# A change to a kernel

A Trainium2 kernel in Tile. Each change is traced through the code before it is run; then its result is given, and at the end why.

## The inputs

From the reference program:

~~~python
D_MODEL = 1024
BATCH = 1
SEQ = 512
DEPTH = 2
HEAD_DIM = 64
D_MIX = D_MODEL
N_MIXERS = 4
N_GROUP_HEADS = D_MIX // (N_MIXERS * HEAD_DIM)
QB = 128
NEG = -1e30
TINY = 1e-30
BIG = 1e9
RMS_EPS = 1e-6
SWA_HEADS = N_GROUP_HEADS
SWA_KV_HEADS = 2
SWA_WINDOW = 128
MLA_HEADS = N_GROUP_HEADS
MLA_Q_RANK = 3 * D_MODEL // 16
MLA_KV_RANK = D_MODEL // 8
MLA_NOPE = 64
MLA_ROPE = 32
MLA_V = 64
ROPE_THETA = 10000.0
NSA_HEADS = N_GROUP_HEADS
NSA_CMP_LEN = 32
NSA_CMP_STRIDE = 16
NSA_CMP_HIDDEN = 128
NSA_SEL_BLOCK = 64
NSA_TOPN = 16
NSA_WINDOW = 512
NSA_N_BRANCH = 3
MOBA_HEADS = N_GROUP_HEADS
MOBA_BLOCK = 256
MOBA_TOPK = 3
D_FF = 4 * D_MODEL
N_ALIBI = SWA_HEADS + NSA_HEADS + MOBA_HEADS
N_ADA = 6
SWA_COLS = (SWA_HEADS + 2 * SWA_KV_HEADS) * HEAD_DIM
MLA_COLS = MLA_Q_RANK + MLA_KV_RANK + MLA_ROPE
NSA_COLS = NSA_HEADS * HEAD_DIM + 2 * NSA_N_BRANCH * HEAD_DIM + NSA_N_BRANCH * NSA_HEADS
MOBA_COLS = 3 * MOBA_HEADS * HEAD_DIM
~~~

The reference program's inputs, by name, type and shape:

~~~text
x: float32 [1, 512, 1024]
c: float32 [1, 1024]
norm_mix_g: float32 [2, 1024]
norm_mlp_g: float32 [2, 1024]
w_ada: float32 [2, 1024, 6144]
b_ada: float32 [2, 6144]
w_in: float32 [2, 1024, 2284]
w_out: float32 [2, 1024, 1024]
swa_sinks: float32 [2, 4]
mla_q_norm_g: float32 [2, 192]
mla_kv_norm_g: float32 [2, 128]
mla_w_uq: float32 [2, 192, 384]
mla_w_ukv: float32 [2, 128, 512]
nsa_cmp_pos_k: float32 [2, 32, 64]
nsa_cmp_pos_v: float32 [2, 32, 64]
nsa_cmp_k_w1: float32 [2, 2048, 128]
nsa_cmp_k_w2: float32 [2, 128, 64]
nsa_cmp_v_w1: float32 [2, 2048, 128]
nsa_cmp_v_w2: float32 [2, 128, 64]
w_up: float32 [2, 1024, 4096]
w_down: float32 [2, 4096, 1024]
final_norm_g: float32 [1024]
~~~

## The kernel

This version passes the check below. Parts that the changes do not touch are left out, as marked.

~~~python
import math
from contextlib import ExitStack
import numpy as np
import concourse.bass as bass
import concourse.tile as tile
from concourse import mybir
from concourse._compat import with_exitstack
F32 = mybir.dt.float32
F32R = mybir.dt.float32r
AF = mybir.ActivationFunctionType
ALU = mybir.AluOpType
AX = mybir.AxisListType
PSUM = bass.MemoryType.PSUM
P = 128
S = 512
D = 1024
KT = D // P
DEPTH = 2
NQ = S // P
NEG = -1e30
TINY = 1e-30
EPS = 1e-6
BIGPOS = 3.0e38
VL = 103
OFF_NMIX, OFF_NMLP, OFF_BADA, OFF_QG, OFF_KVG, OFF_POS, OFF_SINK = 0, 8, 16, 64, 66, 67, 99
OFF_FIN = DEPTH * VL
OFF_C = OFF_FIN + 8
NV = OFF_C + 8
MLA_SCALE = 96 ** -0.5
GELU_K = math.sqrt(2.0 / math.pi)
def wbytes_views(raw, k, n):
    return raw[:, 0 : k * n].rearrange("p (k n) -> p k n", k=k)
class Weights:
    def __init__(self, nc, raw_pool, hl_pool, load_ahead, split_ahead):
        self.nc = nc
        self.raw_pool, self.hl_pool = raw_pool, hl_pool
        self.load_ahead, self.split_ahead = load_ahead, split_ahead
        self.src, self.raws, self.parts = [], {}, {}
        self.pool_lo = False
        self.other_pool = {}
        self.n_load = self.n_split = self.n_get = 0
    def add(self, ap, k, n, split=True, rows=P):
        self.src.append((ap, k, n, split, rows))
    def _load(self):
        i = self.n_load
        ap, k, n, split, rows = self.src[i]
        raw = self.raw_pool.tile([P, 1024], F32, tag="raw", name=f"raw{i}")
        v = wbytes_views(raw, k, n)
        self.nc.sync.dma_start(v[0:rows], ap)
        self.raws[i] = v
        self.n_load += 1
    def _split(self):
# ... lines 53 to 55 left out
        ap, k, n, split, rows = self.src[i]
        raw = self.raws.pop(i)
        if split:
            pool, nb = self.other_pool.get(i, (self.hl_pool, None))
            hi = pool.tile([P, 1024], F32R, tag="whi", name=f"whi{i}", bufs=nb)
            lo = pool.tile([P, 1024], F32R, tag="wlo", name=f"wlo{i}", bufs=nb)
# ... lines 62 to 70 left out
        self.n_split += 1
    def get(self):
        i = self.n_get
        self.n_get += 1
        while self.n_load < min(len(self.src), i + 1 + self.load_ahead):
            self._load()
        while self.n_split < min(len(self.src), i + 1 + self.split_ahead):
            self._split()
        return self.parts.pop(i)
@with_exitstack
def layer_stack(ctx: ExitStack, tc: tile.TileContext, a, out):
    nc = tc.nc
    cons = ctx.enter_context(tc.tile_pool(name="cons", bufs=1))
    rawp = ctx.enter_context(tc.tile_pool(name="rawp", bufs=4))
    hlp = ctx.enter_context(tc.tile_pool(name="hlp", bufs=4))
    hsp = ctx.enter_context(tc.tile_pool(name="hsp", bufs=16))
    smp = ctx.enter_context(tc.tile_pool(name="smp", bufs=2))
    wkp = ctx.enter_context(tc.tile_pool(name="wkp", bufs=2))
    psA = ctx.enter_context(tc.tile_pool(name="psA", bufs=3, space=PSUM))
    psS = ctx.enter_context(tc.tile_pool(name="psS", bufs=2, space=PSUM))
    psT = ctx.enter_context(tc.tile_pool(name="psT", bufs=2, space=PSUM))
    psO = ctx.enter_context(tc.tile_pool(name="psO", bufs=1, space=PSUM))
    def mmbank(name):
        return psA.tile([P, 512], F32, tag="mm", name=name)
    def tmp_tile(name):
        return wkp.tile([P, S], F32, tag="tmp", name=name, bufs=4)
    vecs = cons.tile([P, NV], F32, name="vecs")
    nc.sync.dma_start(vecs, a["vecs"])
    X = {}
    dram = ctx.enter_context(tc.tile_pool(name="dram", bufs=1, space=bass.MemoryType.DRAM))
    xsave = dram.tile([P, KT, S], F32, name="xsave")
    ident = cons.tile([P, P], F32, name="ident")
    ones = cons.tile([P, 1], F32, name="ones")
    nc.gpsimd.memset(ones, 1.0)
    mhalf = cons.tile([P, 8], F32, name="mhalf")
    nc.gpsimd.memset(mhalf, -0.5)
    cs = cons.tile([P, S], F32, name="cs")
    maskL = cons.tile([P, S], F32, name="maskL")
    cbias = cons.tile([P, 16, 32], F32, name="cbias")
    cmask = cons.tile([P, 4, 32], F32, name="cmask")
    bmask = cons.tile([P, 4], F32, name="bmask")
    csum = cons.tile([P, 32], F32, name="csum")
    nc.sync.dma_start(ident, a["ident"])
    def load_consts():
        nc.sync.dma_start(cs, a["cs"])
        nc.sync.dma_start(maskL, a["maskL"])
        nc.sync.dma_start(cbias, a["cbias"])
        nc.sync.dma_start(cmask, a["cmask"])
        nc.sync.dma_start(bmask, a["bmask"])
        nc.sync.dma_start(csum, a["csum"])
    cact = cons.tile([P, KT], F32, name="cact")
    cv = vecs[:, OFF_C : OFF_C + KT]
    ce = smp.tile([P, KT], F32, name="ce")
    nc.scalar.activation(ce, cv, AF.Exp, scale=-1.0)
# ... lines 125 to 127 left out
    cb = cons.tile([P, D], F32, name="cb")
    for half in range(2):
        ps = psA.tile([P, 512], F32, tag="mm", name="cbp")
# ... lines 131 to 137 left out
    mod = [cons.tile([P, 6, KT], F32, name=f"mod{l}") for l in range(DEPTH)]
    W = Weights(nc, rawp, hlp, 3, 3)
    def ada_cols(w, l, part, m):
        off = l * VL + OFF_BADA + 8 * part + m
        nc.vector.tensor_tensor_reduce(
            out=w, in0=w, in1=cb, scale=1.0, scalar=vecs[:, off : off + 1],
            op0=ALU.mult, op1=ALU.add, accum_out=mod[l][:, part, m : m + 1],
        )
    def ada_start(pool, m):
        raw = pool.tile([P, 2, 1024], F32, tag="ada0", name="ada0", bufs=4)
        nc.sync.dma_start(raw, a["wadaP"][m])
        for part in (1, 0):
            ada_cols(raw[:, part, :], 0, part, m)
# ... lines 151 to 153 left out
    last = {}
    def ada_step(n=1, after=None):
        for _ in range(n):
            i = ada_state["i"]
            if i >= len(ada_todo):
                return
            if ada_state["pool"] is None:
                raw = rawp.tile([P, 1024], F32, tag="raw", name="adaw")
            else:
                raw = ada_state["pool"].tile([P, 1024], F32, tag="adaw", name="adaw", bufs=2)
            nc.sync.dma_start(raw, a["wadaD"][i])
            if after is None:
                ada_cols(raw, *ada_todo[i])
            else:
                with tc.issue_after(after.ins):
                    ada_cols(raw, *ada_todo[i])
            ada_state["i"] += 1
    H2 = S // 2
    def cols(half):
        return slice(0, S) if half is None else slice(half * H2, half * H2 + H2)
    class Sums:
        def __init__(self):
            self.acc = wkp.tile([P, S], F32, tag="sqacc", name="sqacc", bufs=1)
            self.done = set()
        def add(self, k, half=None):
            for hv in (0, 1) if half is None else (half,):
                first = hv not in self.done
                self.done.add(hv)
            c = cols(half)
            if first:
                nc.scalar.activation(self.acc[:, c], X["x"][:, k, c], AF.Square)
            else:
                sq = tmp_tile("sq")
                nc.scalar.activation(sq[:, c], X["x"][:, k, c], AF.Square)
                nc.vector.tensor_tensor(self.acc[:, c], self.acc[:, c], sq[:, c], op=ALU.add)
    def rstd_cols(ps, n, scale_cols):
        v = smp.tile([P, 8], F32, tag="rsv", name="rsv")
        for c0, c1, sc in scale_cols:
            nc.vector.tensor_scalar(
                v[:, c0:c1], ps[:, c0:c1], sc, EPS, op0=ALU.mult, op1=ALU.add
            )
        r = smp.tile([P, 8], F32, tag="rs", name="rs")
        nc.gpsimd.tensor_tensor(r[:, 0:n], v[:, 0:n], mhalf[:, 0:n], op=ALU.pow)
        return r
    def bcast_cols(ps, r, c0, n):
        for j in range(n):
            nc.tensor.matmul(
                ps[:, j * P : (j + 1) * P],
                r[:, c0 + j : c0 + j + 1].to_broadcast([P, P]), ident,
                start=True, stop=True,
            )
    def sbank(name):
        return psS.tile([P, 512], F32, tag="sc", name=name)
    def norm_bcast(sums, half):
        ps = sbank("rsb")
        for j in range(2):
            js = slice(half * H2 + j * P, half * H2 + (j + 1) * P)
            nc.tensor.matmul(ps[:, 256 + j : 257 + j], sums.acc[:, js], ones, start=True, stop=True)
        r = rstd_cols(ps[:, 256:258], 2, [(0, 2, 1.0 / D)])
        bcast_cols(ps, r, 0, 2)
        return ps[:, 0:H2]
    def norm_cols(l, goff, psc):
        gs = smp.tile([P, KT], F32, tag="gs", name="gs")
        nc.vector.scalar_tensor_tensor(
            gs, mod[l][:, psc, :], 1.0, vecs[:, l * VL + goff : l * VL + goff + KT],
            op0=ALU.add, op1=ALU.mult,
        )
        return gs
    def norm_tile(hh, k, c, rsb, gk, shk):
        t = tmp_tile("ht")
        nc.vector.scalar_tensor_tensor(t[:, c], X["x"][:, k, c], gk, rsb, op0=ALU.mult, op1=ALU.mult)
        hi, lo = hh[k]
        nc.scalar.activation(hi[:, c], t[:, c], AF.Identity, bias=shk)
        nc.vector.scalar_tensor_tensor(
            lo[:, c], t[:, c], shk, hi[:, c].bitcast(F32), op0=ALU.add, op1=ALU.subtract
        )
    def h_tiles(pool, tag, bufs):
        return [
            tuple(pool.tile([P, S], F32R, tag=tag, name=f"h{x}", bufs=bufs) for x in ("hi", "lo"))
            for _ in range(KT)
        ]
    class Norm:
        def __init__(self, sums, l, goff, psh, psc, pool, tag, bufs):
            self.sums, self.l, self.psh = sums, l, psh
            self.mk = lambda: h_tiles(pool, tag, bufs)
            self.gs = lambda: norm_cols(l, goff, psc)
            self.hh = None
        def half(self, hv):
            rsb = norm_bcast(self.sums, hv)
            if self.hh is None:
                self.hh = self.mk()
                self.gcols = self.gs()
            for k in range(KT):
                norm_tile(
                    self.hh, k, cols(hv), rsb, self.gcols[:, k : k + 1],
                    mod[self.l][:, self.psh, k : k + 1],
                )
    def mm3(ps, w, h, k, first, last, c=slice(0, S)):
        wh, wl = w
        hh, hl = h
        nc.tensor.matmul(ps, wh[:, k, :], hh[:, c], start=first, stop=False)
        nc.tensor.matmul(ps, wh[:, k, :], hl[:, c], start=False, stop=False)
        nc.tensor.matmul(ps, wl[:, k, :], hh[:, c], start=False, stop=last)
    HEAD = 3
    def proj_head(hs, evacs, step=None):
        evacs, rest = evacs[:HEAD], evacs[HEAD:]
        ws = [W.get() for _ in evacs]
# ... lines 261 to 270 left out
        proj_T(hs, rest, step)
    def proj_T(hs, evacs, step=None):
        for f in evacs:
            w = W.get()
            ps = mmbank("pj")
            for k in range(KT):
                mm3(ps, w, hs[k], k, k == 0, k == KT - 1)
            f(ps)
            if step is not None:
                step()
    def proj_x(ks, l, part, sums, norm, save=False):
        def update(ps, m, half):
            c = cols(half)
            last["dve"] = nc.vector.scalar_tensor_tensor(
                X["x"][:, m, c], ps, mod[l][:, part, m : m + 1], X["x"][:, m, c], op0=ALU.mult, op1=ALU.add
            )
            if sums is not None:
                sums.add(m, half)
            if save and (half is None or half == 1):
                nc.sync.dma_start(xsave[:, m, :], X["x"][:, m, :])
        n_full = KT if sums is None else KT - HEAD
        for m in range(n_full):
# ... lines 293 to 296 left out
            update(ps, m, None)
            if part == 5 and l == 0:
                ada_step(1 + m % 2, last["dve"])
        if sums is None:
            return
        ws = [W.get() for _ in range(HEAD)]
        for half in range(2):
            for g in range(HEAD):
                ps = mmbank("px")[:, 0:H2]
                for i, k in enumerate(ks):
                    mm3(ps, ws[g], ks[k], k, i == 0, i == KT - 1, cols(half))
                update(ps, n_full + g, half)
            norm(half)
    def split(hi, lo, src, scale=None):
        nc.scalar.activation(hi, src, AF.Copy)
        last["dve"] = nc.vector.tensor_tensor(lo, src, hi.bitcast(F32), op=ALU.subtract)
    def attention_layer(l, n1, finish):
        vb = l * VL
        W.pool_lo = True
        wT = a["winT"]
        early = (5, 3, 4, 9, 8, 6) if l == 0 else (5, 3, 4, 9, 8)
        for i in early:
            W.add(wT[l, i], KT, P)
        for kv in range(2):
            for g in range(2):
                W.add(a["cw1"][l, kv, :, 8 * g : 8 * g + 8, :], 8, P, split=False)
        if l:
            W.add(wT[l, 6], KT, P)
        for k0, k1 in ((0, 3), (3, 6), (6, 8)):
            W.add(a["winA"][l, :, k0:k1, :], k1 - k0, 268)
        W.add(a["wuq"][l], 2, 512)
        W.add(a["wukv"][l], 1, 512)
        for i in (7, 12, 13, 10, 11):
            W.add(wT[l, i], KT, P)
        W.add(a["winB"][l, :, 0:4, :], 4, 256)
        W.add(a["winB"][l, :, 4:8, :], 4, 256)
        for i in (2, 0, 1):
            W.add(wT[l, i], KT, P)
        for m in range(8):
            W.add(a["wout"][l, m], KT, P)
        if l == 0:
            with tc.tile_pool(name="start", bufs=1) as pool:
                hs, pss = start(pool, 6)
            load_consts()
        else:
            hs = n1.hh
        with ExitStack() as es:
            qp = es.enter_context(tc.tile_pool(name=f"qp{l}", bufs=1))
            sp = es.enter_context(tc.tile_pool(name=f"sp{l}", bufs=2))
            o_tiles = [None] * 8
            def otile(i):
                if o_tiles[i] is None:
                    o_tiles[i] = qp.tile([P, S], F32, tag="o", name=f"o{i}", bufs=4)
                return o_tiles[i]
            def bias_tile(name, h0, n=2, w=512):
                t = qp.tile([P, n, w], F32, tag="bias", name=name, bufs=2)
                nc.sync.dma_start(t, a[name][:, h0 : h0 + n, :])
                return t
            def q_evac(dst, i):
                def f(ps):
                    for h in range(2):
                        q = qp.tile([P, S], F32R, tag="Q", name="q", bufs=6)
                        r, o = slice(64 * h, 64 * h + 64), slice(64 - 64 * h, 128 - 64 * h)
                        nc.scalar.activation(q[r], ps[r], AF.Copy, scale=0.125)
                        nc.vector.scalar_tensor_tensor(
                            q[o], ps[r], 0.125, q[r].bitcast(F32), op0=ALU.mult, op1=ALU.subtract
                        )
                        dst[2 * i + h] = q
                return f
            def k_evac(dst, i, dup_lo=False):
                def f(ps):
                    kl = None
                    for h in range(2):
                        kh = qp.tile([P, S], F32R, tag="KH", name="kh", bufs=6)
                        r, o = slice(64 * h, 64 * h + 64), slice(64 - 64 * h, 128 - 64 * h)
                        nc.scalar.activation(kh[r], ps[r], AF.Copy)
                        nc.scalar.activation(kh[o], ps[r], AF.Copy)
                        if kl is None or dup_lo:
                            kl = qp.tile([P, S], F32R, tag="KL", name="kl", bufs=4)
                        nc.vector.tensor_tensor(kl[r], ps[r], kh[r].bitcast(F32), op=ALU.subtract)
                        if dup_lo:
                            nc.vector.tensor_tensor(kl[o], ps[r], kh[r].bitcast(F32), op=ALU.subtract)
                        dst[2 * i + h] = (kh, kl)
                return f
            def v_evac(v, j, ps, nh):
                src = ps[:, 0 : 64 * nh].rearrange("p (h d) -> p h d", h=nh)
                nc.scalar.activation(v[:, j, :, 0, :], src, AF.Copy)
                nc.vector.tensor_tensor(
                    v[:, j, :, 1, :], src, v[:, j, :, 0, :].bitcast(F32), op=ALU.subtract
                )
            def proj_N(ncols, step, evac):
                ws = [W.get() for _ in range(-(-KT // step))]
                for j in range(NQ):
                    ps = mmbank("pn")
                    o = ps[:, 0:ncols]
                    for k in range(KT):
                        wh, wl = ws[k // step]
                        hh, hl = hs[k]
                        js = slice(j * P, (j + 1) * P)
                        kk = k % step
                        nc.tensor.matmul(o, hh[:, js], wh[:, kk, :], start=(k == 0), stop=False)
                        nc.tensor.matmul(o, hh[:, js], wl[:, kk, :], start=False, stop=False)
                        nc.tensor.matmul(o, hl[:, js], wh[:, kk, :], start=False, stop=(k == KT - 1))
                    evac(j, ps)
            pending = []
            def flush():
                for f in pending:
                    f()
                pending.clear()
            def normalise(e, r, n):
                if n >= 3 - l:
                    nc.vector.tensor_scalar_mul(e, e, r)
                else:
                    nc.scalar.activation(e, e, AF.Copy, scale=r)
            def softmax(scores, widths, biases, scale, init, post):
                nm = smp.tile([P, 4], F32, tag="nm", name="nm", bufs=4)
                den = smp.tile([P, 4], F32, tag="den", name="den", bufs=4)
                rc = smp.tile([P, 4], F32, tag="rc", name="rc", bufs=4)
                es_ = []
                for n in range(NQ):
                    w = widths[n]
                    ps = psS.tile([P, 512], F32, tag="sc", name="sc")
                    scores(n, ps[:, 0:w])
                    e = sp.tile([P, w], F32, tag=f"e{n}", name=f"e{n}")
                    nc.vector.tensor_tensor_reduce(
                        out=e, in0=ps[:, 0:w], in1=biases[n],
                        scale=(scale if isinstance(scale, float) else scale[:, n : n + 1]),
                        scalar=init, op0=ALU.add, op1=ALU.min, accum_out=nm[:, n : n + 1],
                    )
# ... lines 426 to 438 left out
                    else:
                        snk = post[1]
                        se = smp.tile([P, 1], F32, tag="se", name="se", bufs=4)
# ... lines 442 to 448 left out
            def pv(po, vsrc, p, banks, first, last):
                prods = []
                for bi, bank in enumerate(banks):
                    pt = psT.tile([P, 512], F32, tag="pt", name="pt")
# ... lines 453 to 463 left out
                    ph = sp.tile([P, wide], F32R, tag=f"ph{wide}", name=f"ph{bi}")[:, 0:c]
                    pl = sp.tile([P, wide], F32R, tag=f"pl{wide}", name=f"pl{bi}")[:, 0:c]
# ... lines 466 to 468 left out
                for i, (j, q0, ph, pl) in enumerate(prods):
# ... lines 470 to 476 left out
                    else:
                        nc.tensor.matmul(half, vh, pl, start=False, stop=False)
                        nc.tensor.matmul(full, vhl, ph, start=False, stop=end)
            def o_evac(po, mixer, h):
                ot = otile(2 * mixer + h // 2)
                r = slice(64 * (h % 2), 64 * (h % 2) + 64)
                tmp = tmp_tile("otmp")
                nc.scalar.activation(tmp[0:64], po[64:128], AF.Copy)
                nc.vector.tensor_tensor(ot[r], po[0:64], tmp[0:64], op=ALU.add)
# ... lines 486 to 491 left out
            def rel(t):
                return [t[:, 384 - P * n : 512] for n in range(NQ)]
            osplit = [None] * 8
            def o_done(i):
                hi = hsp.tile([P, S], F32R, tag="hs", name=f"ohi{i}")
                lo = hsp.tile([P, S], F32R, tag="hs", name=f"olo{i}")
                split(hi, lo, o_tiles[i])
                osplit[i] = (hi, lo)
            st = {}
            csq, kvq, ckvg = [], [], []
            cq = [
                (
                    qp.tile([P, S], F32R, tag="m", name=f"cqh{i}", bufs=8),
                    qp.tile([P, S], F32R, tag="m", name=f"cql{i}", bufs=8),
# ... lines 506 to 508 left out
            def cq_evac(i, rows):
                def f(ps):
                    g = vecs[0:rows, vb + OFF_QG + i : vb + OFF_QG + i + 1]
                    hi, lo = cq[i]
                    csq.append(qp.tile([P, S], F32, tag="o", name="csq", bufs=4))
                    nc.scalar.activation(csq[i][0:rows], ps[0:rows], AF.Square)
                    nc.scalar.activation(hi[0:rows], ps[0:rows], AF.Copy, scale=g)
                    nc.vector.scalar_tensor_tensor(
                        lo[0:rows], ps[0:rows], g, hi[0:rows].bitcast(F32),
                        op0=ALU.mult, op1=ALU.subtract,
                    )
                    if i == 1:
                        kr, krb = tmp_tile("kr"), tmp_tile("krb")
                        nc.vector.tensor_tensor(kr[64:96], ps[64:96], cs[64:96], op=ALU.mult)
                        nc.vector.tensor_tensor(krb[64:96], ps[96:128], cs[96:128], op=ALU.mult)
                        nc.vector.tensor_tensor(kr[64:96], kr[64:96], krb[64:96], op=ALU.add)
                        split(hi[64:96], lo[64:96], kr[64:96])
                return f
            def ckv_evac(ps):
                g = vecs[:, vb + OFF_KVG : vb + OFF_KVG + 1]
                kvq.append(qp.tile([P, S], F32, tag="o", name="kvq", bufs=4))
                ckvg.append(qp.tile([P, S], F32, tag="o", name="ckvg", bufs=4))
                nc.scalar.activation(kvq[0], ps, AF.Square)
                nc.scalar.activation(ckvg[0], ps, AF.Copy, scale=g)
            nq, nk = {}, {}
            cB = []
            def kcvc_evac(ps):
                for kv in range(2):
                    cB.append(qp.tile([P, 16, 32], F32, tag="m", name="cB", bufs=8))
# ... lines 538 to 550 left out
            if l == 0:
                evacs = [
                    ckv_evac, cq_evac(0, 128), cq_evac(1, 64), k_evac(nk, 0, dup_lo=True),
                    kcvc_evac, q_evac(nq, 0),
                ]
                for f, ps in zip(evacs[:3], pss):
                    f(ps)
            else:
                proj_head(hs, [ckv_evac, cq_evac(0, 128), cq_evac(1, 64)])
            mps = sbank("mlas")
            for j in range(NQ):
                js = slice(j * P, (j + 1) * P)
                nc.tensor.matmul(mps[:, j : j + 1], csq[0][:, js], ones, start=True, stop=False)
# ... lines 564 to 568 left out
            qsc = qp.tile([P, 4], F32, tag="qsc", name="qsc")
# ... lines 570 to 573 left out
            else:
                proj_T(hs, [k_evac(nk, 0, dup_lo=True), kcvc_evac])
            rkb = sbank("rkb")
            bcast_cols(rkb, mr, 4, NQ)
            ckh = qp.tile([P, S], F32R, tag="m", name="ckh", bufs=8)
            ckl = qp.tile([P, S], F32R, tag="m", name="ckl", bufs=8)
            nc.vector.tensor_tensor(ckvg[0], ckvg[0], rkb, op=ALU.mult)
            split(ckh, ckl, ckvg[0])
            krh, krl = cq[1]
            cw2 = qp.tile([P, 192], F32, tag="cw2", name="cw2")
            nc.sync.dma_start(cw2, a["cw2"][l])
            hps = psO.tile([P, 512], F32, tag="po", name="cmph")
            for kv in range(2):
                cw1 = [W.get()[0] for _ in range(2)]
                for g in range(4):
                    for j in range(4):
                        nc.tensor.matmul(
                            hps[32 * j : 32 * j + 32, kv * P : (kv + 1) * P],
                            cB[kv][:, 4 * g + j, :], cw1[g // 2][:, 4 * (g % 2) + j, :],
                            start=(g == 0), stop=(g == 3),
                        )
            hsb = tmp_tile("hsb")
            nc.scalar.activation(hsb[:, 0:256], hps[:, 0:256], AF.Copy)
            hps = psO.tile([P, 512], F32, tag="po", name="cmph2")
            for kv in range(2):
                nc.tensor.matmul(
                    hps[:, 32 * kv : 32 * kv + 32], hsb[:, kv * P : (kv + 1) * P], csum,
                    start=True, stop=True,
                )
            hx = qp.tile([P, 2, 31], F32, tag="hx", name="hx")
            hu = qp.tile([P, 2, 31], F32, tag="hu", name="hu")
            hv = hps[:, 0:64].rearrange("p (v c) -> p v c", v=2)[:, :, 0:31]
            nc.vector.tensor_copy(hx, hv)
            nc.vector.tensor_tensor(hu, hx, hx, op=ALU.mult)
            nc.vector.tensor_tensor(hu, hu, hx, op=ALU.mult)
            nc.vector.scalar_tensor_tensor(hu, hu, 0.044715, hx, op0=ALU.mult, op1=ALU.add)
            nc.scalar.activation(hu, hu, AF.Tanh, scale=GELU_K)
            nc.vector.tensor_scalar(hu, hu, 1.0, 0.5, op0=ALU.add, op1=ALU.mult)
            nc.vector.tensor_tensor(hx, hx, hu, op=ALU.mult)
            grep = qp.tile([P, 4, 32], F32, tag="grep", name="grep")
            nc.gpsimd.memset(grep, 0.0)
            nc.vector.tensor_copy(grep[:, :, 0:31], hx[:, 1:2, :].to_broadcast([P, 4, 31]))
            cps = psO.tile([P, 512], F32, tag="po", name="cmpkv")
            nc.tensor.matmul(cps[:, 0:31], cw2[:, 0:128], hx[:, 0, :], start=True, stop=True)
            nc.tensor.matmul(cps[:, 64:128], grep, cw2[:, 128:192], start=True, stop=True)
            kcs = []
            for part in range(2):
                t = qp.tile([P, S], F32R, tag="m", name="kc", bufs=8)
                nc.gpsimd.memset(t.bitcast(F32), 0.0)
                kcs.append(t)
            for c0, n in ((0, 3), (480, 1)):
                src = cps[:, 0:31].unsqueeze(1).to_broadcast([P, n, 31])
                hi, lo = (
                    t[:, c0 : c0 + 480].rearrange("p (h c) -> p h c", c=160)[:, :, 0:31]
                    if n > 1 else t[:, c0 : c0 + 31].unsqueeze(1)
                    for t in kcs
                )
                split(hi, lo, src)
            vcf = tmp_tile("vcf")[:, 0:256].rearrange("p (h d) -> p h d", h=4)
            nc.vector.tensor_tensor(
                vcf, cps[:, 64:128].unsqueeze(1).to_broadcast([P, 4, 64]),
                bmask.unsqueeze(2).to_broadcast([P, 4, 64]), op=ALU.mult,
            )
            if l:
                proj_T(hs, [q_evac(nq, 0)])
            VA = qp.tile([P, NQ, 4, 2, 64], F32R, tag="VA", name="VA")
            gates = qp.tile([P, NQ, 12], F32, tag="gates", name="gates")
            def va_evac(j, ps):
                v_evac(VA, j, ps, 4)
                nc.scalar.activation(gates[:, j, :], ps[:, 256:268], AF.Exp, scale=-1.0)
            proj_N(268, 3, va_evac)
            nc.vector.tensor_scalar_add(gates, gates, 1.0)
            nc.vector.reciprocal(gates, gates)
            wq, wkv = W.get(), W.get()
            VM = qp.tile([P, NQ, 4, 2, 64], F32R, tag="VB", name="VM")
            for j in range(NQ):
                ps = mmbank("mv")
                js = slice(j * P, (j + 1) * P)
                o = ps[:, 0:256]
                nc.tensor.matmul(o, ckh[:, js], wkv[0][:, 0, 256:512], start=True, stop=False)
                nc.tensor.matmul(o, ckh[:, js], wkv[1][:, 0, 256:512], start=False, stop=False)
                nc.tensor.matmul(o, ckl[:, js], wkv[0][:, 0, 256:512], start=False, stop=True)
                v_evac(VM, j, ps, 4)
            mlaq, mlak = {}, {}
            def mla_k(pair):
                ps = mmbank("mk")
                ms = slice(pair * P, (pair + 1) * P)
                nc.tensor.matmul(ps, wkv[0][:, 0, ms], ckh, start=True, stop=False)
                nc.tensor.matmul(ps, wkv[0][:, 0, ms], ckl, start=False, stop=False)
                nc.tensor.matmul(ps, wkv[1][:, 0, ms], ckh, start=False, stop=True)
                for hh in range(2):
                    h = 2 * pair + hh
                    kh = qp.tile([P, S], F32R, tag="KH", name="mkh", bufs=6)
                    kl = qp.tile([P, S], F32R, tag="KL", name="mkl", bufs=4)
                    r = slice(64 * hh, 64 * hh + 64)
                    nc.scalar.activation(kh[0:64], ps[r], AF.Copy)
                    nc.vector.tensor_tensor(kl[0:64], ps[r], kh[0:64].bitcast(F32), op=ALU.subtract)
                    nc.vector.tensor_copy(kh[64:96], krh[64:96].bitcast(F32))
                    nc.vector.tensor_copy(kl[64:96], krl[64:96].bitcast(F32))
                    mlak[h] = (kh, kl)
            def mla_q(h):
                ps = mmbank("mq")
                ms = slice(h * P, (h + 1) * P)
                for i, kr_ in enumerate((128, 64)):
                    ch, cl = cq[i]
                    nc.tensor.matmul(ps, wq[0][0:kr_, i, ms], ch[0:kr_], start=(i == 0), stop=False)
                    nc.tensor.matmul(ps, wq[0][0:kr_, i, ms], cl[0:kr_], start=False, stop=False)
                    nc.tensor.matmul(ps, wq[1][0:kr_, i, ms], ch[0:kr_], start=False, stop=(i == 1))
                f = tmp_tile("qf")
                f2 = tmp_tile("qf2")
                nc.scalar.activation(f[0:64], ps[0:64], AF.Copy)
                nc.vector.tensor_tensor(f[64:96], ps[64:96], cs[64:96], op=ALU.mult)
                nc.vector.tensor_tensor(f2[64:96], ps[96:128], cs[96:128], op=ALU.mult)
                nc.vector.tensor_tensor(f[64:96], f[64:96], f2[64:96], op=ALU.add)
                qh = qp.tile([P, S], F32R, tag="Q", name="mqh", bufs=6)
                ql = qp.tile([P, S], F32R, tag="Q", name="mql", bufs=6)
                split(qh[0:96], ql[0:96], f[0:96])
                mlaq[h] = (qh, ql)
            def mla_head(h):
                (qh, ql), (kh, kl) = mlaq[h], mlak[h]
                def scores(n, ps):
                    w = P * (n + 1)
                    qs = slice(n * P, n * P + P)
                    nc.tensor.matmul(ps, qh[0:96, qs], kh[0:96, 0:w], start=True, stop=False)
                    nc.tensor.matmul(ps, qh[0:96, qs], kl[0:96, 0:w], start=False, stop=False)
                    nc.tensor.matmul(ps, ql[0:96, qs], kh[0:96, 0:w], start=False, stop=True)
                p = softmax(scores, causal_w, rel(maskL), qsc, BIGPOS, None)
                flush()
                def tail():
                    po = psO.tile([P, 512], F32, tag="po", name="po")
                    pv(po, lambda j: (VM[:, j, h, :, :], VM[:, j, h, 0, :]), p, causal_banks, True, True)
                    o_evac(po, 1, h)
                    if h % 2:
                        o_done(2 + h // 2)
                pending.append(tail)
            mla_k(0)
            mla_q(0)
            mla_q(1)
            mla_head(0)
            ada_step(1, last["dve"])
            mla_k(1)
            mla_q(2)
            mla_head(1)
            ada_step(1, last["dve"])
            vc = qp.tile([P, 4, 2, 64], F32R, tag="m", name="vc", bufs=8)
            split(vc[:, :, 0, :], vc[:, :, 1, :], vcf)
            proj_T(hs, [q_evac(nq, 1)])
            mla_head(2)
            ada_step(1, last["dve"])
            mla_q(3)
            biasN = [bias_tile("biasN", 0), bias_tile("biasN", 2)]
            cst = psS.tile([P, 512], F32, tag="sc", name="csc")
            for h in range(4):
                for i, t in enumerate(kcs):
                    nc.tensor.matmul(
                        cst, t[:, h * P : (h + 1) * P], nq[h], start=(h == 0 and i == 0),
                        stop=(h == 3 and i == 1),
                    )
            css = tmp_tile("css")
            nc.scalar.activation(css, cst, AF.Copy)
            cps2 = psT.tile([P, 512], F32, tag="pt", name="cps2")
            for n in range(NQ):
                nc.tensor.transpose(
                    cps2[:, n * P : (n + 1) * P], css[:, n * P : (n + 1) * P], ident
                )
            ce_ = tmp_tile("ce_").rearrange("p (a c) -> p a c", c=32)
            cm = smp.tile([P, 16], F32, tag="cm", name="cm")
            nc.vector.tensor_tensor(ce_, cps2.rearrange("p (a c) -> p a c", c=32), cbias, op=ALU.add)
            nc.vector.tensor_reduce(cm, ce_, axis=AX.X, op=ALU.max)
            nc.vector.tensor_tensor(ce_, ce_, cm.unsqueeze(2).to_broadcast([P, 16, 32]), op=ALU.subtract)
            nc.scalar.activation(ce_, ce_, AF.Exp)
            c4 = ce_.rearrange("p (n h) c -> p n h c", h=4)
# ... lines 746 to 748 left out
            cd = smp.tile([P, 16], F32, tag="cd", name="cd")
# ... lines 750 to 757 left out
            pct = psT.tile([P, 512], F32, tag="pt", name="pct")
# ... lines 759 to 763 left out
            pch = qp.tile([P, S], F32R, tag="m", name="pch", bufs=8)
            pcl = qp.tile([P, S], F32R, tag="m", name="pcl", bufs=8)
# ... lines 766 to 771 left out
            def fill():
                if fills:
                    fills.pop(0)()
            def proj_VB():
                VB.append(qp.tile([P, NQ, 4, 2, 64], F32R, tag="VB", name="VB"))
                proj_N(256, 4, lambda j, ps: v_evac(VB[0], j, ps, 4))
            VB = []
# ... lines 779 to 784 left out
            for h in range(4):
                pos_ = {}
                for br in range(2):
                    kh, kl = nk[br]
                    r = slice(64 * (h % 2), 64 * (h % 2) + 64)
                    def scores(n, ps, kh=kh, kl=kl, r=r, h=h):
                        w = P * (n + 1)
                        qs = slice(n * P, n * P + P)
                        nc.tensor.matmul(ps, nq[h][:, qs], kh[:, 0:w], start=True, stop=False)
                        nc.tensor.matmul(ps, nq[h][r, qs], kl[r, 0:w], start=False, stop=True)
# ... lines 795 to 800 left out
                    def tail(h=h, br=br, p=p, pos_=pos_):
                        if br == 0:
                            pos_["po"] = psO.tile([P, 512], F32, tag="po", name="po")
# ... lines 804 to 819 left out
            for h in range(4):
                kh, kl = mk[h]
                r = slice(64 * (h % 2), 64 * (h % 2) + 64)
                def scores(n, ps, kh=kh, kl=kl, r=r, h=h):
                    w = P * (n + 1)
                    qs = slice(n * P, n * P + P)
                    nc.tensor.matmul(ps, mq[h][:, qs], kh[:, 0:w], start=True, stop=False)
                    nc.tensor.matmul(ps, mq[h][r, qs], kl[r, 0:w], start=False, stop=True)
                p = softmax(scores, causal_w, rel(biasM[h // 2][:, h % 2, :]), -1.0, BIGPOS, None)
                flush()
                def tail(h=h, p=p):
                    po = psO.tile([P, 512], F32, tag="po", name="po")
                    pv(po, lambda j: (VB[0][:, j, h, :, :], VB[0][:, j, h, 0, :]), p, causal_banks, True, True)
                    o_evac(po, 3, h)
                    if h % 2:
                        o_done(6 + h // 2)
# ... lines 836 to 840 left out
            nsink = smp.tile([P, 4], F32, tag="nsink", name="nsink")
# ... lines 842 to 847 left out
            for h in range(4):
# ... lines 849 to 852 left out
                def scores(n, ps, q=q, kh=kh, kl=kl, r=r):
                    k0 = P * max(n - 1, 0)
                    k1 = P * (n + 1)
                    qs = slice(n * P, n * P + P)
                    nc.tensor.matmul(ps, q[:, qs], kh[:, k0:k1], start=True, stop=False)
                    nc.tensor.matmul(ps, q[r, qs], kl[r, k0:k1], start=False, stop=True)
# ... lines 859 to 864 left out
                def tail(h=h, p=p, g=g):
                    po = psO.tile([P, 512], F32, tag="po", name="po")
                    pv(po, lambda j: (VA[:, j, g, :, :], VA[:, j, g, 0, :]), p, swa_banks, True, True)
                    o_evac(po, 0, h)
                    if h % 2:
                        o_done(h // 2)
# ... lines 871 to 875 left out
    def mlp_layer(l, ap_, hs, sums, norm):
        if True:
# ... lines 878 to 888 left out
            def up_evac(c, m):
                def f(ps):
                    r = ap_.tile([P, S], F32, tag="r", name="r", bufs=2)
                    t = ap_.tile([P, S], F32, tag="t", name="t", bufs=2)
                    if c % 2:
                        hi, lo = (
                            ap_.tile([P, S], F32R, tag="act", name=f"a{x}", bufs=16) for x in range(2)
                        )
                    else:
                        hi, lo = (hsp.tile([P, S], F32R, tag="hs", name=f"a{x}") for x in range(2))
                    nc.scalar.activation(r, ps, AF.Relu)
                    nc.vector.scalar_tensor_tensor(t, ps, 0.0, r, op0=ALU.max, op1=ALU.mult)
                    split(hi, lo, t)
                    acts[c, m] = (hi, lo)
# ... lines 903 to 910 left out
    def start(pool, n):
        X["x"] = pool.tile([P, KT, S], F32, name="x0")
# ... lines 913 to 917 left out
        rsb = psO.tile([P, 512], F32, tag="po", name="rsb0")
        ps = sbank("nsum")
# ... lines 920 to 925 left out
        hs = h_tiles(hsp, "hs", 16)
        pss = [mmbank("pj") for _ in range(min(n, 3))]
        pss += [psT.tile([P, 512], F32, tag="pt", name="pj") for _ in range(min(n, 5) - 3)]
        pss += [sbank("pj") for _ in range(n - 5)]
        W.other_pool.update({i: (pool, n - 4) for i in range(4, n)})
        ws = []
        gs = smp.tile([P, KT], F32, tag="gs", name="gs")
# ... lines 933 to 954 left out
        return hs, pss
    def final_half(sums, hv):
        rsb = norm_bcast(sums, hv)
        c = cols(hv)
        for k0 in range(0, KT, 2):
            y = tmp_tile("y").rearrange("p (k t) -> p k t", k=2)
            for k in (k0, k0 + 1):
                nc.vector.scalar_tensor_tensor(
                    y[:, k - k0, :], X["x"][:, k, c], vecs[:, OFF_FIN + k : OFF_FIN + k + 1], rsb,
                    op0=ALU.mult, op1=ALU.mult,
                )
            nc.sync.dma_start(out[:, k0 : k0 + 2, c], y)
    n1 = None
    for l in range(DEPTH):
        box = {}
        def finish(ks, l=l, box=box):
            box["ks"] = ks
        attention_layer(l, n1, finish)
        with tc.tile_pool(name=f"mlp{l}", bufs=1) as ap_:
            X["x"] = ap_.tile([P, KT, S], F32, name="x")
# ... lines 975 to 989 left out
def _shape_constants():
# ... lines 991 to 993 left out
    q = np.arange(P)[:, None]
    def table(width, slope, lo, hi):
        dist = q - (np.arange(width)[None, :] - (width - P))
        ok = (dist >= lo) & (dist < hi)
        return np.where(ok, -(f(slope) * dist.astype(f)), f(NEG)).astype(f)
# ... lines 999 to 1023 left out
def _ktiles(w):
    return w.reshape(-1, P, w.shape[1]).transpose(1, 0, 2)
def _layout(i):
# ... lines 1027 to 1031 left out
    def cols(t):
        return t.reshape(-1, P).T
# ... lines 1034 to 1055 left out
    tiles = [
        np.concatenate([hd[0], hd[2]]), np.concatenate([hd[1], hd[3]]), 256 + r(128),
        512 + r(128), np.concatenate([640 + r(64), 832 + r(32), 848 + r(16), 832 + r(16)]), 704 + r(128),
        864 + r(128), 992 + r(128), 1120 + r(128), np.concatenate([1248 + r(64), 1376 + r(64)]),
        1516 + r(128), 1644 + r(128), 1772 + r(128), 1900 + r(128),
    ]
# ... lines 1062 to 1065 left out
    def mk(wt):
        L, K, M = wt.shape
        return wt.reshape(L, K // P, P, M // P, P).transpose(0, 3, 2, 1, 4)
# ... lines 1069 to 1081 left out
def kernel(**inputs):
# ... lines 1083 to 1086 left out
    aps = {
        k: nc.dram_tensor(f"in_{k}", t.shape, F32, kind="ExternalInput").ap() for k, t in arrays.items()
    }
    out = nc.dram_tensor("out_t", (P, KT, S), F32, kind="ExternalOutput").ap()
# ... lines 1091 to 1096 left out
~~~

## The check

Each version is built for the chip and then run in the instruction-level simulator with its race detector on. The run must end, and the outputs must be finite and agree with the reference within bounds. A version can fail by a data race, a semaphore race, a deadlock, NaN or inf, wrong values, a read of memory that it has not written, or a refusal by the build. The simulator fills memory that was never written with NaN and refuses most reads of bytes that still belong to an earlier tile. Tile gives a tile its slot at its first write; tiles of one tag take their slots in the order in which the code first writes them, while other ready work may be reordered; a deadlock over slots is found when the kernel is built.

## Change 1, to the kernel above

~~~diff
--- before.py
+++ after.py
@@ -317,15 +317,15 @@
         early = (5, 3, 4, 9, 8, 6) if l == 0 else (5, 3, 4, 9, 8)
         for i in early:
             W.add(wT[l, i], KT, P)
-        for kv in range(2):
-            for g in range(2):
-                W.add(a["cw1"][l, kv, :, 8 * g : 8 * g + 8, :], 8, P, split=False)
+        W.add(a["wuq"][l], 2, 512)
+        W.add(a["wukv"][l], 1, 512)
         if l:
             W.add(wT[l, 6], KT, P)
         for k0, k1 in ((0, 3), (3, 6), (6, 8)):
             W.add(a["winA"][l, :, k0:k1, :], k1 - k0, 268)
-        W.add(a["wuq"][l], 2, 512)
-        W.add(a["wukv"][l], 1, 512)
+        for kv in range(2):
+            for g in range(2):
+                W.add(a["cw1"][l, kv, :, 8 * g : 8 * g + 8, :], 8, P, split=False)
         for i in (7, 12, 13, 10, 11):
             W.add(wT[l, i], KT, P)
         W.add(a["winB"][l, :, 0:4, :], 4, 256)
@@ -384,9 +384,10 @@
                 nc.vector.tensor_tensor(
                     v[:, j, :, 1, :], src, v[:, j, :, 0, :].bitcast(F32), op=ALU.subtract
                 )
-            def proj_N(ncols, step, evac):
-                ws = [W.get() for _ in range(-(-KT // step))]
-                for j in range(NQ):
+            def proj_N(ncols, step, evac, js_=range(NQ), ws=None):
+                if ws is None:
+                    ws = [W.get() for _ in range(-(-KT // step))]
+                for j in js_:
                     ps = mmbank("pn")
                     o = ps[:, 0:ncols]
                     for k in range(KT):
@@ -398,6 +399,7 @@
                         nc.tensor.matmul(o, hh[:, js], wl[:, kk, :], start=False, stop=False)
                         nc.tensor.matmul(o, hl[:, js], wh[:, kk, :], start=False, stop=(k == KT - 1))
                     evac(j, ps)
+                return ws
             pending = []
             def flush():
                 for f in pending:
@@ -580,70 +582,6 @@
             nc.vector.tensor_tensor(ckvg[0], ckvg[0], rkb, op=ALU.mult)
             split(ckh, ckl, ckvg[0])
             krh, krl = cq[1]
-            cw2 = qp.tile([P, 192], F32, tag="cw2", name="cw2")
-            nc.sync.dma_start(cw2, a["cw2"][l])
-            hps = psO.tile([P, 512], F32, tag="po", name="cmph")
-            for kv in range(2):
-                cw1 = [W.get()[0] for _ in range(2)]
-                for g in range(4):
-                    for j in range(4):
-                        nc.tensor.matmul(
-                            hps[32 * j : 32 * j + 32, kv * P : (kv + 1) * P],
-                            cB[kv][:, 4 * g + j, :], cw1[g // 2][:, 4 * (g % 2) + j, :],
-                            start=(g == 0), stop=(g == 3),
-                        )
-            hsb = tmp_tile("hsb")
-            nc.scalar.activation(hsb[:, 0:256], hps[:, 0:256], AF.Copy)
-            hps = psO.tile([P, 512], F32, tag="po", name="cmph2")
-            for kv in range(2):
-                nc.tensor.matmul(
-                    hps[:, 32 * kv : 32 * kv + 32], hsb[:, kv * P : (kv + 1) * P], csum,
-                    start=True, stop=True,
-                )
-            hx = qp.tile([P, 2, 31], F32, tag="hx", name="hx")
-            hu = qp.tile([P, 2, 31], F32, tag="hu", name="hu")
-            hv = hps[:, 0:64].rearrange("p (v c) -> p v c", v=2)[:, :, 0:31]
-            nc.vector.tensor_copy(hx, hv)
-            nc.vector.tensor_tensor(hu, hx, hx, op=ALU.mult)
-            nc.vector.tensor_tensor(hu, hu, hx, op=ALU.mult)
-            nc.vector.scalar_tensor_tensor(hu, hu, 0.044715, hx, op0=ALU.mult, op1=ALU.add)
-            nc.scalar.activation(hu, hu, AF.Tanh, scale=GELU_K)
-            nc.vector.tensor_scalar(hu, hu, 1.0, 0.5, op0=ALU.add, op1=ALU.mult)
-            nc.vector.tensor_tensor(hx, hx, hu, op=ALU.mult)
-            grep = qp.tile([P, 4, 32], F32, tag="grep", name="grep")
-            nc.gpsimd.memset(grep, 0.0)
-            nc.vector.tensor_copy(grep[:, :, 0:31], hx[:, 1:2, :].to_broadcast([P, 4, 31]))
-            cps = psO.tile([P, 512], F32, tag="po", name="cmpkv")
-            nc.tensor.matmul(cps[:, 0:31], cw2[:, 0:128], hx[:, 0, :], start=True, stop=True)
-            nc.tensor.matmul(cps[:, 64:128], grep, cw2[:, 128:192], start=True, stop=True)
-            kcs = []
-            for part in range(2):
-                t = qp.tile([P, S], F32R, tag="m", name="kc", bufs=8)
-                nc.gpsimd.memset(t.bitcast(F32), 0.0)
-                kcs.append(t)
-            for c0, n in ((0, 3), (480, 1)):
-                src = cps[:, 0:31].unsqueeze(1).to_broadcast([P, n, 31])
-                hi, lo = (
-                    t[:, c0 : c0 + 480].rearrange("p (h c) -> p h c", c=160)[:, :, 0:31]
-                    if n > 1 else t[:, c0 : c0 + 31].unsqueeze(1)
-                    for t in kcs
-                )
-                split(hi, lo, src)
-            vcf = tmp_tile("vcf")[:, 0:256].rearrange("p (h d) -> p h d", h=4)
-            nc.vector.tensor_tensor(
-                vcf, cps[:, 64:128].unsqueeze(1).to_broadcast([P, 4, 64]),
-                bmask.unsqueeze(2).to_broadcast([P, 4, 64]), op=ALU.mult,
-            )
-            if l:
-                proj_T(hs, [q_evac(nq, 0)])
-            VA = qp.tile([P, NQ, 4, 2, 64], F32R, tag="VA", name="VA")
-            gates = qp.tile([P, NQ, 12], F32, tag="gates", name="gates")
-            def va_evac(j, ps):
-                v_evac(VA, j, ps, 4)
-                nc.scalar.activation(gates[:, j, :], ps[:, 256:268], AF.Exp, scale=-1.0)
-            proj_N(268, 3, va_evac)
-            nc.vector.tensor_scalar_add(gates, gates, 1.0)
-            nc.vector.reciprocal(gates, gates)
             wq, wkv = W.get(), W.get()
             VM = qp.tile([P, NQ, 4, 2, 64], F32R, tag="VB", name="VM")
             for j in range(NQ):
@@ -709,17 +647,82 @@
             mla_k(0)
             mla_q(0)
             mla_q(1)
+            if l:
+                proj_T(hs, [q_evac(nq, 0)])
             mla_head(0)
             ada_step(1, last["dve"])
+            VA = qp.tile([P, NQ, 4, 2, 64], F32R, tag="VA", name="VA")
+            gates = qp.tile([P, NQ, 12], F32, tag="gates", name="gates")
+            def va_evac(j, ps):
+                v_evac(VA, j, ps, 4)
+                nc.scalar.activation(gates[:, j, :], ps[:, 256:268], AF.Exp, scale=-1.0)
+            wsA = proj_N(268, 3, va_evac, (0, 1))
+            mla_head(1)
+            ada_step(1, last["dve"])
+            proj_N(268, 3, va_evac, (2, 3), wsA)
+            nc.vector.tensor_scalar_add(gates, gates, 1.0)
+            nc.vector.reciprocal(gates, gates)
+            cw2 = qp.tile([P, 192], F32, tag="cw2", name="cw2")
+            nc.sync.dma_start(cw2, a["cw2"][l])
+            hps = mmbank("cmph")
+            for kv in range(2):
+                cw1 = [W.get()[0] for _ in range(2)]
+                for g in range(4):
+                    for j in range(4):
+                        nc.tensor.matmul(
+                            hps[32 * j : 32 * j + 32, kv * P : (kv + 1) * P],
+                            cB[kv][:, 4 * g + j, :], cw1[g // 2][:, 4 * (g % 2) + j, :],
+                            start=(g == 0), stop=(g == 3),
+                        )
             mla_k(1)
             mla_q(2)
-            mla_head(1)
+            mla_head(2)
             ada_step(1, last["dve"])
+            hsb = tmp_tile("hsb")
+            nc.scalar.activation(hsb[:, 0:256], hps[:, 0:256], AF.Copy)
+            hps = mmbank("cmph2")
+            for kv in range(2):
+                nc.tensor.matmul(
+                    hps[:, 32 * kv : 32 * kv + 32], hsb[:, kv * P : (kv + 1) * P], csum,
+                    start=True, stop=True,
+                )
+            hx = qp.tile([P, 2, 31], F32, tag="hx", name="hx")
+            hu = qp.tile([P, 2, 31], F32, tag="hu", name="hu")
+            hv = hps[:, 0:64].rearrange("p (v c) -> p v c", v=2)[:, :, 0:31]
+            nc.vector.tensor_copy(hx, hv)
+            nc.vector.tensor_tensor(hu, hx, hx, op=ALU.mult)
+            nc.vector.tensor_tensor(hu, hu, hx, op=ALU.mult)
+            nc.vector.scalar_tensor_tensor(hu, hu, 0.044715, hx, op0=ALU.mult, op1=ALU.add)
+            nc.scalar.activation(hu, hu, AF.Tanh, scale=GELU_K)
+            nc.vector.tensor_scalar(hu, hu, 1.0, 0.5, op0=ALU.add, op1=ALU.mult)
+            nc.vector.tensor_tensor(hx, hx, hu, op=ALU.mult)
+            grep = qp.tile([P, 4, 32], F32, tag="grep", name="grep")
+            nc.gpsimd.memset(grep, 0.0)
+            nc.vector.tensor_copy(grep[:, :, 0:31], hx[:, 1:2, :].to_broadcast([P, 4, 31]))
+            cps = mmbank("cmpkv")
+            nc.tensor.matmul(cps[:, 0:31], cw2[:, 0:128], hx[:, 0, :], start=True, stop=True)
+            nc.tensor.matmul(cps[:, 64:128], grep, cw2[:, 128:192], start=True, stop=True)
+            kcs = []
+            for part in range(2):
+                t = qp.tile([P, S], F32R, tag="m", name="kc", bufs=8)
+                nc.gpsimd.memset(t.bitcast(F32), 0.0)
+                kcs.append(t)
+            for c0, n in ((0, 3), (480, 1)):
+                src = cps[:, 0:31].unsqueeze(1).to_broadcast([P, n, 31])
+                hi, lo = (
+                    t[:, c0 : c0 + 480].rearrange("p (h c) -> p h c", c=160)[:, :, 0:31]
+                    if n > 1 else t[:, c0 : c0 + 31].unsqueeze(1)
+                    for t in kcs
+                )
+                split(hi, lo, src)
+            vcf = tmp_tile("vcf")[:, 0:256].rearrange("p (h d) -> p h d", h=4)
+            nc.vector.tensor_tensor(
+                vcf, cps[:, 64:128].unsqueeze(1).to_broadcast([P, 4, 64]),
+                bmask.unsqueeze(2).to_broadcast([P, 4, 64]), op=ALU.mult,
+            )
             vc = qp.tile([P, 4, 2, 64], F32R, tag="m", name="vc", bufs=8)
             split(vc[:, :, 0, :], vc[:, :, 1, :], vcf)
             proj_T(hs, [q_evac(nq, 1)])
-            mla_head(2)
-            ada_step(1, last["dve"])
             mla_q(3)
             biasN = [bias_tile("biasN", 0), bias_tile("biasN", 2)]
             cst = psS.tile([P, 512], F32, tag="sc", name="csc")
~~~

### Trace

1. Hunks in the diff's order.
- Weight queue: the four `cw1` entries move behind `winA`, while `wuq` and `wukv` move ahead of it. This touches the tags `raw`, `whi` and `wlo`.
- `proj_N`: gains `js_` and `ws`, and returns `ws`. Tag `mm`.
- Removal of the compression chain, of layer 1's `q_evac(nq, 0)`, and of the `VA`/`gates` block from before `wq, wkv = W.get(), W.get()`.
- Reinsertion between the MLA heads: `VA` for j 0,1 after head 0, `VA` for j 2,3 after head 1, then the `cw1` matmuls, `mla_k(1)`, `mla_q(2)`, head 2 and the rest of the chain. `cmph`, `cmph2` and `cmpkv` move from psO tag `po` to psA tag `mm`.

2. Does each `W.get()` still receive the right weight? Layer 0 numbering is now: 0-5 early, 6 `wuq`, 7 `wukv`, 8-10 `winA` (3, 3 and 2 k-tiles), 11-14 `cw1`, 15 wT7. The gets after the six start projections are `wq`=6, `wkv`=7, `wsA`=8,9,10, `cw1`=11..14, and then `q_evac(nq, 1)`=15. Layer 1 starts with five early entries, then `wuq`, `wukv`, wT6, `winA`, `cw1`. Its gets run in that order too, with `proj_T(hs, [q_evac(nq, 0)])` after `mla_q(1)` taking wT6. The queue matches in both layers.

3. `proj_N` by hand: ceil(8/3)=3 gets, and `wsA` is the returned list. The second call passes it and performs no get. j runs 0,1 and then 2,3, so every `VA[:, j]` and `gates[:, j]` is written before `tensor_scalar_add` and `reciprocal`. No index is missed.

4. Slots for split weights. `hlp` has `bufs=4`, and tags `whi` and `wlo` take one slot each per split entry. `get` runs `while self.n_split < min(len(self.src), i + 1 + self.split_ahead)` with `split_ahead` 3. Only entries 4 and 5 go elsewhere, by `W.other_pool.update({i: (pool, n - 4) for i in range(4, n)})` with n=6.
- get(5) splits entries up to 8.
- get(6) splits up to 9. Entries 6,7,8,9 then fill the four slots once 0-3 are released by the start projections.
- get(7) splits entry 10, the last `winA` piece. It is the fifth live split weight.
Lines 53-55 and 62-70 of `_split` are left out, but the two `pool.tile` calls for hi and lo are printed and entry 10 has the default `split=True`.

5. Question: which of 6,7,8,9 can be released before entry 10 is needed? Their last readers are:
- 6 (`wq`): read by `mla_q(3)`, placed after `proj_T(hs, [q_evac(nq, 1)])`.
- 7 (`wkv`): read by `mla_k(1)`, now placed after both halves of `VA` and after the `cw1` matmuls.
- 8 and 9: read by `proj_N` for all of j=0..3, since `wsA` is retained for the second call.
Entry 10 itself supplies k=6,7: `ws[k // step]` gives `ws[2]`. Every j needs it before its `stop=(k == KT - 1)` matmul and its evacuation.

6. Could the scheduler escape by running later work early? Ready work may be reordered, so each release is tested against the `mm` banks. psA has `bufs=3`. First writes of tag `mm` follow code order: pn0, pn1, pn2, pn3, `cmph`, then `mk` of `mla_k(1)`, `mq` of `mla_q(2)`, and so on to `mq` of `mla_q(3)`.
- pn0, pn1 and pn2 can each take a bank and accumulate k=0..5 from entries 8 and 9. None can be completed or evacuated without entry 10.
- pn3 needs a fourth bank. No earlier `mm` bank can become free, so its k=0..5 matmuls cannot run, and entries 8 and 9 keep their readers.
- `mk` of `mla_k(1)` follows pn3 and `cmph` in tag order, so entry 7 stays held.
- `mq` of `mla_q(3)` is later still, so entry 6 stays held.
The circle is closed: entry 10 waits for a slot from 6,7,8,9; each of those waits for a reader needing an `mm` bank behind pn0..pn2; those three wait for entry 10. More favourable interleavings do not open it.

7. Cross-check with the passing order, so that the count is not a misreading. There, layer 0 has `cw1` at 6-9, `winA` at 10-12, `wuq` 13, `wukv` 14, wT7 15, wT12 16 and wT13 17. get(14) asks for entry 17 while 13-16 are live, so it too is delayed. Yet nothing before `mla_q(3)` needs 17: `mla_k(1)` and the wT7 projection use 14 and 15, and those get through. wT7's own release, after `proj_T(hs, [q_evac(nq, 1)])`, already gives 17 a slot. The old delay resolves; the new one has its consumer in front of all releases.

8. Tag `m`, 8 slots: `cq` 4, `cB` 2, `ckh` and `ckl` make 8. The two `kc` tiles can take the `cB` slots once the `cw1` matmuls end, and `vc` can take `ckh`'s or `ckl`'s after `mla_k(1)`. This closes by itself.

9. Tags `KH` (6) and `KL` (4): `nk` holds 2 and 2, and `mla_k(0)` takes 2 and 2. `mla_k(1)` takes the last two `KH` slots, and its `KL` pair comes from heads 0 and 1, whose scores precede it in code. Tag `Q`, 6: `nq` 2 plus `mla_q(0)` and `mla_q(1)` 4; `mla_q(2)` follows head 0's release. No further cycle.

10. PSUM in the moved chain: `cmph` is written in all four 32-partition quadrants over columns 0:256, and `hsb` reads exactly those. Its groups at kv=0 and kv=1 run one after the other in each quadrant, each from `start=(g == 0)` to `stop=(g == 3)`. The Trainium skill's PSUM page says that a first matmul clears flags and leaves data, so the finished kv=0 columns survive. `cmpkv` is read in 0:31 and 64:128, both written. Moving to `mm` keeps one bank per tile.

11. Data order in the moved chain: head 2 uses `mlaq[2]` and `mlak[2]`, made by `mla_q(2)` and `mla_k(1)` just before. `kcs` and `vcf` are written before `cst` and `vc` read them. `cw2` is loaded before `cps`. Values would be right if execution got there.

12. Weighing: the queue, indices, values and banks hold, but in layer 0 the split of entry 10 cannot get a `whi`/`wlo` slot on any schedule allowed by tag order. The forecast is a deadlock over slots, found as the kernel is built, before any data fault could show.

Verdict before the run: it deadlocks (chance of passing: 4 in 100).

### Result

The version deadlocked.

~~~text
DeadlockException: Deadlock detected!
Tile whi10_573 (needed by I-575, InstActivation from kernel.py::63) is waiting for a slot of tag 'whi' of pool 'hlp' (bufs=4); all of that tag's slots are held by whi6_263, whi7_279, whi8_295, whi9_567.
Tile biasM_1746 (needed by I-1747, InstDMACopy from kernel.py::353) is waiting for a slot of tag 'bias' of pool 'qp0' (bufs=2); all of that tag's slots are held by biasN_1154, biasN_1156.
Tile kc_1087 (needed by I-1088, InstMemset from kernel.py::708) is waiting for a slot of tag 'm' of pool 'qp0' (bufs=8); all of that tag's slots are held by cB_537, cB_539, ckh_560, ckl_561, cqh0_482, cqh1_484, cql0_483, cql1_485.
Tile adaw_835 (needed by I-836, InstDMACopy from kernel.py::164) is waiting for a slot of tag 'raw' of pool 'rawp' (bufs=4); all of that tag's slots are held by raw10_571, raw11_696, raw12_698, raw13_700.
Tile pn_866 (needed by I-867, InstMatmult from kernel.py::398) is waiting for a slot of tag 'mm' of pool 'psA' (bufs=3); all of that tag's slots are held by pn_702, pn_730, pn_838.
If the tiles on a line above must be live at the same time, raise bufs= for their tag or give some of them another tag.
  line 1094, in kernel: with tile.TileContext(nc) as tc:
~~~

## Trying a fix

Steps 4 to 6 found this fault: `whi10_573` waits on tag `whi` (bufs=4), held by `whi6_263`, `whi7_279`, `whi8_295` and `whi9_567`, while `pn_866` waits behind three `pn` banks. A repair can free entry 7 first: `mla_k(1)` ahead of `proj_N` does so without more SBUF.

~~~diff
--- before.py
+++ after.py
@@ -652,4 +652,5 @@
             mla_head(0)
             ada_step(1, last["dve"])
+            mla_k(1)
             VA = qp.tile([P, NQ, 4, 2, 64], F32R, tag="VA", name="VA")
             gates = qp.tile([P, NQ, 12], F32, tag="gates", name="gates")
@@ -675,5 +676,4 @@
                             start=(g == 0), stop=(g == 3),
                         )
-            mla_k(1)
             mla_q(2)
             mla_head(2)
~~~

The `mk` bank now precedes every `pn` bank, so entry 7 ends its use without entry 10, whose split takes that slot in both layers. The last `mkl` tile waits for head 1's scores, which need no `mm` bank; `KH` totals six. Entries 15 to 17 reuse slots 8 to 10. The remaining risk is a later cycle over `raw` or `hs`, with part of the code left out; it looks small. Chance of passing: 86 in 100.

The patched version passed the check.

The run confirms that the patched version builds without the circle and gives right values in the simulator; it was not run on a chip. The patch cures the fault, and both halves of `proj_N` stay between the heads. The numbers of the try are those of layer 0: counted from layer 1's own first entry, `wukv` is 6 and wT6 is 7, so what `mla_k(1)` frees there is `wukv`, not entry 7. It gives up only the place of `mla_k(1)` after the `cw1` matmuls. A larger `bufs` for `hlp` would take 8 KiB per partition for one more pair; no run tested it.

## Why change 1 failed

The rule comes from the message and the stated slot behaviour: a slot returns only after its tile's last reader, and tiles of one tag are first written in code order. Before the change, `winA` stood ahead of `wuq` and `wukv`, and `proj_N(268, 3, va_evac)` ran whole before `wq, wkv = W.get(), W.get()`, so its pieces were split, used and released without needing a later entry.

On a chip. The build stops while the instructions are being ordered, so no program exists and nothing reaches a chip.

The trace in hindsight. Steps 4 to 6 decided it, and the message and the passing run bear them out. Step 4 leaned on `_split`, partly left out, but the message settles that entries 6 to 10 take `whi` slots.

The pass of the patched version also supports steps 8, 10 and 11 on tag `m`, PSUM and values, since the moved chain is unchanged there. Step 9 counted on head 1's scores preceding `mla_k(1)` in code. In the patched version they follow it, and the second `mkl` tile can still get its slot, because those scores need no `mm` bank.

To carry over. When a prefetched weight queue is reordered or its consumer is split around other work, number the entries and list which are live at each `get`. Then check that at least one release can come without the first consumer of the waiting entry. A release that stands later in the code may still run early, unless slots of some tag, here the PSUM banks, hold its readers back behind that consumer.
